# A change to a kernel

A Trainium2 kernel in Tile. Each change is traced through the code before it is run; then its result is given, and at the end why.

## The inputs

From the reference program:

~~~python
D_MODEL = 1024
BATCH = 1
SEQ = 1024
DEPTH = 2
N_MIXERS = 2
CONV_EXPAND = 2
CONV_WIDTH = D_MODEL * CONV_EXPAND
CONV_K = 3
HEAD_DIM = 64
HEADS_PER_GROUP = D_MODEL // HEAD_DIM
DILATED_GROUPS = ((128, 1), (512, 4), (2048, 16))
N_GROUPS = len(DILATED_GROUPS)
ATTN_WIDTH = HEADS_PER_GROUP * HEAD_DIM
QKV_COLS = N_GROUPS * 3 * ATTN_WIDTH
BLOCK = 128
N_BUCKETS = 32
MAX_DISTANCE = 2048
EPS = 1e-6
N_CONV_LAYERS = (DEPTH + 1) // 2
N_ATTN_LAYERS = DEPTH // 2
kernel_name = "hybrid_shortconv_dilated_attn_trunk"
_drawn_inputs = setup_inputs
def setup_inputs(seed: int = 0) -> dict:
    key = jax.random.key(seed)
    ks = jax.random.split(key, 12)
    f32 = jnp.float32
    nc, na = N_CONV_LAYERS, N_ATTN_LAYERS
    x = jax.random.normal(ks[0], (BATCH, SEQ, D_MODEL), f32)
    conv_norm = 1.0 + 0.1 * jax.random.normal(ks[1], (nc, D_MODEL), f32)
    conv_w_in = jax.random.normal(ks[2], (nc, D_MODEL, 4 * CONV_WIDTH), f32) * D_MODEL ** -0.5
    conv_w = jax.random.normal(ks[3], (nc, CONV_K, CONV_WIDTH), f32) * CONV_K ** -0.5
    conv_w_out = jax.random.normal(ks[4], (nc, CONV_WIDTH, D_MODEL), f32) * CONV_WIDTH ** -0.5
    attn_norm = 1.0 + 0.1 * jax.random.normal(ks[5], (na, D_MODEL), f32)
    attn_w_in = jax.random.normal(ks[6], (na, D_MODEL, QKV_COLS + ATTN_WIDTH), f32) * D_MODEL ** -0.5
    attn_q_gain = 1.0 + 0.1 * jax.random.normal(ks[7], (na, N_GROUPS, HEAD_DIM), f32)
    attn_k_gain = 1.0 + 0.1 * jax.random.normal(ks[8], (na, N_GROUPS, HEAD_DIM), f32)
    attn_w_out = jax.random.normal(ks[9], (na, ATTN_WIDTH, D_MODEL), f32) * ATTN_WIDTH ** -0.5
    rel_bias = 0.5 * jax.random.normal(ks[10], (N_BUCKETS, N_GROUPS * HEADS_PER_GROUP), f32)
    return {"x": x, "conv_norm": conv_norm, "conv_w_in": conv_w_in, "conv_w": conv_w,
            "conv_w_out": conv_w_out, "attn_norm": attn_norm, "attn_w_in": attn_w_in,
            "attn_q_gain": attn_q_gain, "attn_k_gain": attn_k_gain, "attn_w_out": attn_w_out,
            "rel_bias": rel_bias}
def setup_inputs(seed=0):
    import zlib
    import numpy as np
    out = dict(_drawn_inputs(seed))
    spreads = {}
    factors = {'attn_norm': 4.017, 'attn_q_gain': 8.0, 'attn_k_gain': 8.0}
    for name, (base, spread) in spreads.items():
        noise = np.random.default_rng([zlib.crc32(name.encode()), seed]).standard_normal(out[name].shape)
        drawn = base * np.exp(spread * noise) if base else spread * noise
        out[name] = __import__('jax').numpy.asarray(drawn.astype(out[name].dtype))
    for name, factor in factors.items():
        out[name] = (out[name] * factor).astype(out[name].dtype)
    return out
~~~

## The kernel

This version passes the check below. Parts that the changes do not touch are left out, as marked.

~~~python
import math
from contextlib import ExitStack
import numpy as np
import concourse.bass as bass
import concourse.tile as tile
from concourse import mybir
from concourse._compat import with_exitstack
F32 = mybir.dt.float32
F32R = mybir.dt.float32r
I32 = mybir.dt.int32
AF = mybir.ActivationFunctionType
OP = mybir.AluOpType
AX = mybir.AxisListType
PSUM = bass.MemoryType.PSUM
DRAM = bass.MemoryType.DRAM
P = 128
D = 1024
S = 1024
KT = D // P
HALF = 512
E = 2048
NE = E // P
H = 16
HP = H // 2
G = 3
EPS = 1e-6
NEG = -1.0e30
@with_exitstack
def trunk(ctx: ExitStack, tc: tile.TileContext, a, out):
    nc = tc.nc
    consts = ctx.enter_context(tc.tile_pool(name="consts", bufs=1))
    dram = ctx.enter_context(tc.tile_pool(name="dram", bufs=1, space=DRAM))
    bigp = ctx.enter_context(tc.tile_pool(name="bigp", bufs=1))
    wp = ctx.enter_context(tc.tile_pool(name="wp", bufs=4))
    def const(name, shape):
        t = consts.tile(shape, F32, name=name)
        nc.gpsimd.dma_start(t, a[name])
        return t
    def load_w(src, n=1024):
        lo = wp.tile([P, 1024], F32R, name="wlo", tag="wlo", bufs=3)[:, :n]
        hi = wp.tile([P, 1024], F32R, name="whi", tag="whi", bufs=3)[:, :n]
        raw = wp.tile([P, 1024], F32, name="wraw", tag="wraw", bufs=2)[:, :n]
        nc.sync.dma_start(raw, src)
        nc.scalar.activation(hi, raw, AF.Copy)
        nc.vector.tensor_tensor(lo, raw, hi.bitcast(F32), op=OP.subtract)
        return hi, lo
    def rsqrt(pool, src, n, name, y=None):
        if y is None:
            y = pool.tile([P, n], F32, name=name, tag=name)
        t = pool.tile([P, n], F32, name=name + "t", tag=name + "t")
        nc.vector.tensor_scalar(y.bitcast(I32), src.bitcast(I32), -0.5, 1597463007.0, op0=OP.mult, op1=OP.add)
        for _ in range(3):
            nc.vector.tensor_tensor(t, y, y, op=OP.mult)
            nc.vector.scalar_tensor_tensor(t, t, -0.5, src, op0=OP.mult, op1=OP.mult)
            nc.vector.scalar_tensor_tensor(y, t, 1.5, y, op0=OP.add, op1=OP.mult)
        return y
    g1 = const("conv_norm", [P, KT])
    ident = const("ident", [P, P])
    ones = consts.tile([P, 1], F32, name="ones")
    nc.gpsimd.memset(ones, 1.0)
    ms2 = consts.tile([P, 24], F32, name="ms2")
    sqacc = consts.tile([P, S], F32, name="sqacc")
    def mean_square(pool, acc, ps, n, view):
        for j in range(n):
            nc.tensor.matmul(ps[:, j:j + 1], view(acc, j), ones, start=True, stop=True)
    bigs = ExitStack()
    big = bigs.enter_context(tc.tile_pool(name="big", bufs=1))
    h = big.tile([P, KT, 2, S], F32R, name="h", tag="big")
    y32 = bigp.tile([P, NE, S], F32, name="y32", tag="big")
    x1d = dram.tile([KT, P, S], F32, name="x1d")
    vecd = dram.tile([G, H, 512], F32, name="vecd")
    sk0 = dram.tile([H, P * 385], F32, name="sk0")
    sk1 = dram.tile([H, P * 385], F32, name="sk1")
    sk2 = dram.tile([H, P * 257], F32, name="sk2")
    szd = dram.tile([HP, P, S], F32, name="szd")
    yd = dram.tile([HP, P, S], F32, name="yd")
    od = dram.tile([HP, S, 2, 132], F32, name="od")
    with tc.tile_pool(name="rp", bufs=1) as rp, tc.tile_pool(name="cps", bufs=7, space=PSUM) as cps, \
            tc.tile_pool(name="cst", bufs=1, space=PSUM) as cst:
        R = rp.tile([P, S], F32, name="R")
        R2 = rp.tile([P, S], F32, name="R2")
        with tc.tile_pool(name="xp", bufs=8) as xp:
            for hf in range(2):
                cs = slice(hf * HALF, hf * HALF + HALF)
                for kt in range(KT):
                    xt = xp.tile([P, HALF], F32, name="xt", tag="xt")
                    (nc.sync if kt % 2 else nc.scalar).dma_start(xt, a["x"][hf, kt])
                    hi, lo = h[:, kt, 0, cs], h[:, kt, 1, cs]
                    nc.scalar.activation(hi, xt, AF.Copy, scale=g1[:, kt:kt + 1])
                    nc.vector.scalar_tensor_tensor(lo, xt, g1[:, kt:kt + 1], hi.bitcast(F32), op0=OP.mult,
                                                   op1=OP.subtract)
                    if kt == 0:
                        nc.scalar.activation(sqacc[:, cs], xt, AF.Square)
                    else:
                        sq = xp.tile([P, HALF], F32, name="sq", tag="sq", bufs=2)
                        nc.scalar.activation(sq, xt, AF.Square)
                        nc.gpsimd.tensor_tensor(sqacc[:, cs], sqacc[:, cs], sq, op=OP.add)
                ps = cst.tile([P, HALF], F32, name="st", tag="st")
                mean_square(xp, sqacc, ps, 4, lambda t, j: t[:, hf * HALF + j * P:hf * HALF + (j + 1) * P])
                ms = xp.tile([P, 4], F32, name="ms", tag="ms")
                nc.vector.tensor_scalar(ms, ps[:, :4], 1.0 / D, EPS, op0=OP.mult, op1=OP.add)
                rt = rsqrt(xp, ms, 4, "rt")
                pb = cst.tile([P, HALF], F32, name="st", tag="st")
                for j in range(4):
                    nc.tensor.transpose(pb[:, j * P:(j + 1) * P], rt[:, j:j + 1].to_broadcast([P, P]), ident)
                nc.scalar.activation(R[:, cs], pb, AF.Copy)
                nc.scalar.activation(R2[:, cs], R[:, cs], AF.Square)
        cw = const("conv_w", [P, NE, 3])
        g2 = const("attn_norm", [P, KT])
        def tables(vp, v):
            if v == 0:
                nc.gpsimd.dma_start(rel[:32], a["rel_bias"])
                nc.gpsimd.memset(rel[32:33], NEG)
            oh = vp.tile([33, 512], F32, name="oh", tag="oh", bufs=1)
            nc.gpsimd.dma_start(oh, a["onehot"][v])
            pv = cst.tile([P, HALF], F32, name="st", tag="st")
            nc.tensor.matmul(pv[:H], rel[:, v * H:(v + 1) * H], oh, start=True, stop=True)
            vs = vp.tile([H, 512], F32, name="vs", tag="vs", bufs=1)
            nc.scalar.activation(vs, pv[:H], AF.Copy)
            nc.gpsimd.dma_start(vecd[v], vs)
        def skew(v, h0):
            sk, w = ((sk0, 384), (sk1, 384), (sk2, 256))[v]
            nc.gpsimd.dma_start(sk[h0:h0 + 4].rearrange("h (i m) -> i h m", m=w + 1)[:, :, :w],
                                vecd[v, h0:h0 + 4][None, :, :w].to_broadcast([P, 4, w]))
        with tc.tile_pool(name="cp", bufs=2) as cp:
            rel = cp.tile([33, G * H], F32, name="rel", tag="rel", bufs=1)
            for e in range(NE):
                if e == 1:
                    for v in range(G):
                        tables(cp, v)
                elif 2 <= e < 14:
                    skew((e - 2) // 4, 4 * ((e - 2) % 4))
                vb = cp.tile([P, 2 + S], F32, name="vb", tag="vb")
                nc.gpsimd.memset(vb[:, 0:2], 0.0)
                us, sz, pB = {}, {}, {}
                W = {}
                def unit(k, hf):
                    cs = slice(hf * HALF, hf * HALF + HALF)
                    if k not in W:
                        W[k] = load_w(a["conv_w_in"][e, k])
                    whi, wlo = W[k]
                    ps = cps.tile([P, HALF], F32, name="pp", tag="pp")
                    for kt in range(KT):
                        ws = slice(kt * P, kt * P + P)
                        nc.tensor.matmul(ps, whi[:, ws], h[:, kt, 0, cs], start=(kt == 0), stop=False)
                        nc.tensor.matmul(ps, whi[:, ws], h[:, kt, 1, cs], start=False, stop=False)
                        nc.tensor.matmul(ps, wlo[:, ws], h[:, kt, 0, cs], start=False, stop=(kt == KT - 1))
                    if k == 0:
                        us[hf] = cp.tile([P, HALF], F32, name="us", tag="us")
                        nc.vector.tensor_tensor(us[hf], ps, R2[:, cs], op=OP.mult)
                    elif k == 1:
                        nc.vector.tensor_tensor(vb[:, 2 + hf * HALF:2 + hf * HALF + HALF], ps, us[hf], op=OP.mult)
                    elif k == 2:
                        zs = cp.tile([P, HALF], F32, name="zs", tag="zs")
                        nc.vector.tensor_tensor(zs, ps, R[:, cs], op=OP.mult)
                        sz[hf] = cp.tile([P, HALF], F32, name="sz", tag="sz")
                        nc.scalar.activation(sz[hf], zs, AF.Silu)
                        nc.gpsimd.tensor_tensor(sz[hf], sz[hf], R[:, cs], op=OP.mult)
                    else:
                        t = cp.tile([P, HALF], F32, name="t", tag="t")
                        o = hf * HALF
                        nc.scalar.activation(t, vb[:, o:o + HALF], AF.Copy, scale=cw[:, e, 0:1])
                        nc.vector.scalar_tensor_tensor(t, vb[:, o + 1:o + 1 + HALF], cw[:, e, 1:2], t, op0=OP.mult,
                                                       op1=OP.add)
                        nc.vector.scalar_tensor_tensor(t, vb[:, o + 2:o + 2 + HALF], cw[:, e, 2:3], t, op0=OP.mult,
                                                       op1=OP.add)
                        nc.vector.tensor_tensor(t, ps, t, op=OP.mult)
                        nc.gpsimd.tensor_tensor(y32[:, e, cs], t, sz[hf], op=OP.mult)
                if e == 0:
                    order = [(k, hf) for ks in ((0, 1), (2, 3)) for hf in range(2) for k in ks]
                else:
                    order = [(k, hf) for k in range(4) for hf in range(2)]
                for k, hf in order:
                    unit(k, hf)
    yhl = big.tile([P, NE, 2, HALF], F32R, name="yhl", tag="big")
    with tc.tile_pool(name="ops", bufs=7, space=PSUM) as ops, tc.tile_pool(name="op", bufs=3) as op, \
            tc.tile_pool(name="x1p", bufs=10) as x1p:
        x1t = {}
        h1 = None
        def split(hf):
            cs = slice(hf * HALF, hf * HALF + HALF)
            for kt in range(NE):
                hi, lo = yhl[:, kt, 0], yhl[:, kt, 1]
                nc.scalar.activation(hi, y32[:, kt, cs], AF.Copy)
                nc.vector.tensor_tensor(lo, y32[:, kt, cs], hi.bitcast(F32), op=OP.subtract)
        def make_h1(hf, dt):
            cs = slice(hf * HALF, hf * HALF + HALF)
            hi, lo = h1[:, dt, 0, cs], h1[:, dt, 1, cs]
            nc.scalar.activation(hi, x1t[hf, dt], AF.Copy, scale=g2[:, dt:dt + 1])
            nc.vector.scalar_tensor_tensor(lo, x1t[hf, dt], g2[:, dt:dt + 1], hi.bitcast(F32), op0=OP.mult,
                                           op1=OP.subtract)
        for hf in range(2):
            cs = slice(hf * HALF, hf * HALF + HALF)
            split(hf)
            if hf == 1:
                h1 = bigp.tile([P, KT, 2, S], F32R, name="h1", tag="big")
                for dt in range(KT):
                    make_h1(0, dt)
            for dt in range(KT):
                xt = op.tile([P, HALF], F32, name="xr", tag="xr")
                nc.gpsimd.dma_start(xt, a["x"][hf, dt])
                ps = ops.tile([P, HALF], F32, name="pp", tag="pp")
# ... lines 203 to 210 left out
                x1 = x1p.tile([P, HALF], F32, name="x1", tag="x1")
# ... lines 212 to 216 left out
                else:
                    sq = op.tile([P, HALF], F32, name="sq", tag="sq", bufs=2)
# ... lines 219 to 224 left out
    gain = const("gain", [P, G, 2])
    nc.vector.tensor_scalar(gain[:, :, 0:1], gain[:, :, 0:1], 0.125, None, op0=OP.mult)
    rtok = consts.tile([P, 24], F32, name="rtok")
    er2 = consts.tile([P, 32], F32, name="er2")
    with tc.tile_pool(name="pp", bufs=3, space=PSUM) as pp, tc.tile_pool(name="sp", bufs=2, space=PSUM) as sp, \
            tc.tile_pool(name="ptp", bufs=1, space=PSUM) as ptp, tc.tile_pool(name="opp", bufs=2, space=PSUM) as opp, \
            tc.tile_pool(name="ap", bufs=2) as ap, tc.tile_pool(name="sm", bufs=2) as sm, \
            tc.manual_schedule(engines={mybir.EngineType.PE}):
        def temp(shape):
            t = ap.tile(shape, F32, name="tmp", tag="tmp", bufs=4)
            return t
        def raw_tile():
            t = ap.tile([P, HALF], F32, name="raw", tag="raw", bufs=4)
            return t
        def qk_tile(dt):
            t = ap.tile([P, S], dt, name="qk", tag="qk", bufs=10)
            return t
        R1 = sqacc
        def stats():
            ps = pp.tile([P, HALF], F32, name="pp", tag="pp")
            for g in range(G):
                mean_square(sm, sqacc, ps[:, 8 * g:], 8, lambda t, j: blk(t, g, j))
            nc.vector.tensor_scalar(ms2, ps[:, :24], 1.0 / D, EPS, op0=OP.mult, op1=OP.add)
            rsqrt(sm, ms2, 24, "rt", rtok)
            for hf in range(2):
                pb = pp.tile([P, HALF], F32, name="pp", tag="pp")
                for j in range(4):
                    b = hf * 4 + j
                    nc.tensor.transpose(pb[:, j * P:(j + 1) * P], rtok[:, b:b + 1].to_broadcast([P, P]), ident)
                nc.scalar.activation(R1[:, hf * HALF:(hf + 1) * HALF], pb, AF.Copy)
                pb2 = pp.tile([P, HALF], F32, name="pp", tag="pp")
                for j in range(4):
                    b = hf * 4 + j
                    nc.tensor.transpose(pb2[:, j * P:(j + 1) * P], ms2[:, b:b + 1].to_broadcast([P, P]), ident)
                mt = temp([P, HALF])
                nc.vector.transpose(mt.rearrange("p (c q) -> p c q", q=32), pb2.rearrange("p (c q) -> p c q", q=32))
                nc.vector.tensor_scalar(er2[:, hf * 16:(hf + 1) * 16],
                                        mt.rearrange("p (c q) -> p c q", q=32)[:, :, 0], EPS, None, op0=OP.mult)
        def blk(t, g, b):
            if g == 0:
                return t[:, b * P:(b + 1) * P]
            if g == 1:
                return t.rearrange("p (n s c) -> p c n s", n=2, c=4)[:, b // 2, b % 2]
            return t.rearrange("p (i r) -> p r i", r=8)[:, b]
        items = []
        marks = {}
        def item(load=None):
            it = {"load": load, "thunks": [], "w": None}
            items.append(it)
            return it
        def project(it, load, hfs, done):
            it = item(load) if it is None else it
            def kt_step(hf, kt):
                cs = slice(hf * HALF, hf * HALF + HALF)
                whi, wlo = it["w"]
                if kt == 0:
                    it["ps"] = pp.tile([P, HALF], F32, name="pp", tag="pp")
                ps = it["ps"]
                ws = slice(kt * P, kt * P + P)
                nc.tensor.matmul(ps, whi[:, ws], h1[:, kt, 0, cs], start=(kt == 0), stop=False)
                nc.tensor.matmul(ps, whi[:, ws], h1[:, kt, 1, cs], start=False, stop=False)
                nc.tensor.matmul(ps, wlo[:, ws], h1[:, kt, 0, cs], start=False, stop=(kt == KT - 1))
                if kt == KT - 1:
                    done(hf, ps)
            for hf in hfs:
                for kt in range(KT):
                    it["thunks"].append((0.645, lambda hf=hf, kt=kt: kt_step(hf, kt)))
        def proj_z(hp):
            def done(hf, ps):
                cs = slice(hf * HALF, hf * HALF + HALF)
                zs = temp([P, HALF])
                nc.vector.tensor_tensor(zs, ps, R1[:, cs], op=OP.mult)
                nc.scalar.activation(zs, zs, AF.Silu)
                nc.gpsimd.dma_start(szd[hp, :, cs], zs)
            project(None, lambda: load_w(a["wz"][hp]), (0, 1), done)
        QK = {}
        def proj_qk(hp, g):
            u = {}
            def done(which):
                def f(hf, ps):
                    if "st" not in u:
                        u["st"] = sm.tile([P, 2, 32], F32, name="st", tag="st")
                    raw = raw_tile()
                    u[which, hf] = raw
                    nc.scalar.activation(raw, ps, AF.Copy, scale=gain[:, g, which:which + 1])
                    sq = temp([P, HALF])
                    nc.scalar.activation(sq, ps, AF.Square)
                    nc.vector.tensor_reduce(out=u["st"][:, which, hf * 16:(hf + 1) * 16],
                                            in_=sq.rearrange("p (c q) -> p c q", q=32), op=OP.add, axis=AX.X,
                                            apply_transpose=True)
                return f
            for which in range(2):
                project(None, lambda which=which: load_w(a["wqk"][hp, g, which]), (0, 1), done(which))
            def norm():
                pst = pp.tile([P, HALF], F32, name="pp", tag="pp")
                nc.tensor.matmul(pst[:, :64], swap, u["st"].rearrange("p w c -> p (w c)"), start=True, stop=True)
                ag = sm.tile([P, 2, 32], F32, name="ag", tag="ag")
                nc.vector.scalar_tensor_tensor(ag, pst[:, :64].rearrange("p (w c) -> p w c", w=2), 1.0 / 64,
                                               er2[:, None, :].to_broadcast([P, 2, 32]), op0=OP.mult, op1=OP.add)
                ri = rsqrt(sm, ag.rearrange("p w c -> p (w c)"), 64, "ri")
                if g == 2:
                    t = [qk_tile(F32), qk_tile(F32)]
                else:
                    t = [qk_tile(F32R) for _ in range(5)]
                    q0, q1, ql, k0, k1 = t
                    q0f, q1f, k0f, k1f = (x.bitcast(F32) for x in (q0, q1, k0, k1))
                QK[hp, g] = t
                lo, up = slice(0, 64), slice(64, 128)
                for which in range(2):
                    for hf in range(2):
                        cs = slice(hf * HALF, hf * HALF + HALF)
                        raw = u[which, hf]
                        rb = temp([P, HALF])
                        nc.vector.transpose(rb.rearrange("p (c q) -> p c q", q=32),
                                            ri[:, which * 32 + hf * 16:which * 32 + (hf + 1) * 16, None]
                                            .to_broadcast([P, 16, 32]))
                        if g == 2:
                            nc.gpsimd.tensor_tensor(t[which][:, cs], raw, rb, op=OP.mult)
                            continue
                        nc.gpsimd.tensor_tensor(raw, raw, rb, op=OP.mult)
                        if which == 0:
                            nc.scalar.activation(q0[lo, cs], raw[lo], AF.Copy)
                            nc.scalar.activation(q0[up, cs], raw[lo], AF.Copy)
                            nc.scalar.activation(q1[lo, cs], raw[up], AF.Copy)
                            nc.scalar.activation(q1[up, cs], raw[up], AF.Copy)
                            nc.vector.tensor_tensor(ql[lo, cs], raw[lo], q0f[lo, cs], op=OP.subtract)
                            nc.vector.tensor_tensor(ql[up, cs], raw[up], q1f[up, cs], op=OP.subtract)
                        else:
                            nc.scalar.activation(k0[lo, cs], raw[lo], AF.Copy)
                            nc.scalar.activation(k1[up, cs], raw[up], AF.Copy)
                            nc.vector.tensor_tensor(k0[up, cs], raw[lo], k0f[lo, cs], op=OP.subtract)
                            nc.vector.tensor_tensor(k1[lo, cs], raw[up], k1f[up, cs], op=OP.subtract)
            return norm
        VS = {}
        def proj_v(quad, g):
            it = item(lambda: (load_w(a["wv"][quad, g, 0]), load_w(a["wv"][quad, g, 1])))
            wide = {}
            def step(b, kt):
                if (quad, g) not in VS:
                    VS[quad, g] = ap.tile([P, 8, 256], F32, name="V", tag="V")
                V = VS[quad, g]
                if b % 2 == 0 and kt == 0:
                    wide["ps"] = pp.tile([P, 2, 256], F32, name="pp", tag="pp")
                ps = wide["ps"][:, b % 2]
                whi, wlo = it["w"][kt // 4]
                ws = slice((kt % 4) * 256, (kt % 4) * 256 + 256)
                hs, hl = blk(h1[:, kt, 0], g, b), blk(h1[:, kt, 1], g, b)
                nc.tensor.matmul(ps, hs, whi[:, ws], start=(kt == 0), stop=False)
                nc.tensor.matmul(ps, hs, wlo[:, ws], start=False, stop=False)
                nc.tensor.matmul(ps, hl, whi[:, ws], start=False, stop=(kt == KT - 1))
                if kt == KT - 1 and b % 2:
                    for j in (b - 1, b):
                        nc.scalar.activation(V[:, j], wide["ps"][:, j % 2], AF.Copy,
                                             scale=rtok[:, 8 * g + j:8 * g + j + 1])
            for b in range(8):
                for kt in range(KT):
                    it["thunks"].append((0.325, lambda b=b, kt=kt: step(b, kt)))
        flip = [0]
        def copy(dst, src):
            flip[0] += 1
            if flip[0] % 2:
                nc.vector.tensor_copy(dst, src)
            else:
                nc.scalar.activation(dst, src, AF.Copy)
        def attention(hp, g):
# ... lines 390 to 392 left out
            def begin():
# ... lines 394 to 396 left out
                for s in range(2):
                    b0 = ap.tile([P, 256], F32, name="bt", tag="bt", bufs=4)
# ... lines 399 to 402 left out
                if g == 2:
                    u["or"] = ap.tile([P, 8, 2, 132], F32, name="or", tag="or", bufs=1)
                    nc.gpsimd.dma_start(u["or"], od[hp].rearrange("(i r) g e -> i r g e", r=8))
                    u["sz"] = ap.tile([P, S], F32, name="sz", tag="sz")
                    nc.gpsimd.dma_start(u["sz"], szd[hp])
                u["nl"] = sm.tile([P, 8, 4], F32, name="nl", tag="nl", bufs=3)
            def nml(j, s):
                return u["nl"][:, j, s:s + 1], u["nl"][:, j, 2 + s:3 + s]
            def make(s, js, po_new, po_last, first):
                st = {}
                hs = lo if s == 0 else up
                def A():
# ... lines 415 to 417 left out
                    ps = sp.tile([P, 4, P], F32, name="ps", tag="ps")
                    xs = ap.tile([P, 4, P], F32, name="xs", tag="xs")
# ... lines 420 to 449 left out
                def B():
                    pt = ptp.tile([P, 4, P], F32, name="pt", tag="pt")
                    n = len(st["c"])
                    for i, c in enumerate(st["c"]):
                        nc.tensor.transpose(pt[:, i], st["xs"][:, c[0]], ident)
                    pts = ap.tile([P, 4, P], F32, name="pts", tag="pts")
                    copy(pts[:, :n], pt[:, :n])
                    st["pts"] = pts
                def C():
                    if po_new:
                        u["po"] = opp.tile([P, 4, P], F32, name="po", tag="po")
                    po = u["po"]
                    V = VS[quad, g]
                    c0 = (hp % 2) * 128 + 64 * s
                    for i, (x, j, vb, f, l) in enumerate(st["c"]):
                        nc.tensor.matmul(po[:, j % 4, 64 * s:64 * s + 64], st["pts"][:, i], V[:, vb, c0:c0 + 64],
                                         start=f, stop=l)
                    if po_last:
                        finish(js[-1] // 4)
                return [A, B, C]
            def finish(q):
                if g < 2:
                    ow = ap.tile([P, 4, 132], F32, name="ow", tag="ow", bufs=1)
# ... lines 473 to 483 left out
                f = sm.tile([P, 4, 3, 2], F32, name="f", tag="f")
                den = sm.tile([P, 4, 3, 2], F32, name="den", tag="den")
                mx = sm.tile([P, 4, 1, 2], F32, name="mx", tag="mx")
# ... lines 487 to 499 left out
                def weigh(eng, o, i, w):
                    eng.tensor_tensor(o, i, f[:, :, w, :, None].to_broadcast([P, 4, 2, 64]), op=OP.mult)
# ... lines 502 to 507 left out
            def D(q):
                pt = ptp.tile([P, 4, P], F32, name="pt", tag="pt")
                for rr in range(4):
                    nc.tensor.transpose(pt[:, rr], u["oa", q][:, rr].rearrange("p s e -> p (s e)"), ident)
                yv = u["sz"].rearrange("p (i r) -> p r i", r=8)[:, 4 * q:4 * q + 4]
                nc.vector.tensor_tensor(yv, pt, yv, op=OP.mult)
                if q == 1:
                    nc.gpsimd.dma_start(yd[hp], u["sz"])
            steps = []
            for q in range(2):
                for s in range(2):
                    for js in ([[4 * q, 4 * q + 1, 4 * q + 2, 4 * q + 3]] if g == 2 else
                               [[4 * q, 4 * q + 1], [4 * q + 2, 4 * q + 3]]):
                        first = not steps
                        po_new = s == 0 and js[0] == 4 * q
                        po_last = s == 1 and js[-1] == 4 * q + 3
                        steps.append(make(s, js, po_new, po_last, first))
                        if g == 2 and po_last:
                            steps[-1] += [lambda: None, lambda q=q: D(q)]
            return steps
        units = []
        for quad in range(4):
            for g in range(G):
                for hp in (2 * quad, 2 * quad + 1):
                    units.append((hp, g))
        pending = None
        for n, (hp, g) in enumerate(units):
            norm = proj_qk(hp, g)
            if pending is not None:
                items[pending[0]]["thunks"].insert(4 if pending[2] else 8, (0.15, pending[1]))
            pending = (len(items), norm, hp % 2 == 1)
            if hp % 2 == 0:
                proj_v(hp // 2, g)
            if n == 0:
                items[1]["thunks"].append((1.0, stats))
                for i in range(HP):
                    proj_z(i)
            marks[hp, g] = len(items)
        items.append({"load": None, "thunks": [(0.15, pending[1])], "w": None})
        y2 = {}
        def split_y(kt):
            if not y2:
                y2[-1] = bigp.tile([P, KT, 2, S], F32R, name="y2", tag="big")
            hl = y2[-1][:, kt]
            for hf in range(2):
                cs = slice(hf * HALF, hf * HALF + HALF)
                yt = raw_tile()
                nc.sync.dma_start(yt, yd[kt, :, cs])
                nc.scalar.activation(hl[:, 0, cs], yt, AF.Copy)
                nc.vector.tensor_tensor(hl[:, 1, cs], yt, hl[:, 0, cs].bitcast(F32), op=OP.subtract)
        part = {}
        def out1(dt):
            it = item(lambda: load_w(a["wo1"][dt], 768))
            def step(hf, kt):
                cs = slice(hf * HALF, hf * HALF + HALF)
                if dt == 0 and hf == 0 and kt == 0:
                    for i in range(6):
                        split_y(i)
                if hf == 0 and kt == 0:
                    part[dt] = qk_tile(F32)
                    nc.gpsimd.dma_start(part[dt], x1d[dt])
                whi, wlo = it["w"]
                if kt == 0:
                    it["ps"] = pp.tile([P, HALF], F32, name="pp", tag="pp")
                ps = it["ps"]
                ws = slice(kt * P, kt * P + P)
                hl = y2[-1][:, kt]
                nc.tensor.matmul(ps, whi[:, ws], hl[:, 0, cs], start=(kt == 0), stop=False)
                nc.tensor.matmul(ps, whi[:, ws], hl[:, 1, cs], start=False, stop=False)
                nc.tensor.matmul(ps, wlo[:, ws], hl[:, 0, cs], start=False, stop=(kt == 5))
                if kt == 5:
                    nc.vector.tensor_tensor(part[dt][:, cs], ps, part[dt][:, cs], op=OP.add)
            for hf in range(2):
                for kt in range(6):
                    it["thunks"].append((0.645, lambda hf=hf, kt=kt: step(hf, kt)))
        for dt in range(KT):
            out1(dt)
        flat = []
        ends = {}
        for n, it in enumerate(items):
            if n == 0:
                flat.append((0, lambda it=it: it.update(w=it["load"]())))
            if n + 1 < len(items) and items[n + 1]["load"]:
                flat.append((0, lambda nx=items[n + 1]: nx.update(w=nx["load"]())))
            flat += it["thunks"]
            for k, v in marks.items():
                if v == n:
                    ends[k] = sum(c for c, _ in flat)
        pos = [0, 0.0]
        def fill(to):
            while pos[0] < len(flat) and pos[1] < to:
                c, f = flat[pos[0]]
                f()
                pos[0] += 1
                pos[1] += c
        LEAD = 8.0
        steps = []
        total = sum(c for c, _ in flat)
        for n, un in enumerate(units):
            st = attention(*un)
            t0 = ends[un] + LEAD
            t1 = ends[units[n + 1]] + LEAD if n + 1 < len(units) else t0 + 24.0
            for i, x in enumerate(st):
                steps.append((t0 + (t1 - t0) * i / len(st), (t1 - t0) / len(st), x))
        for k in range(len(steps) + 4):
            for lag in range(5):
                if 0 <= k - lag < len(steps) and lag < len(steps[k - lag][2]):
                    if k < len(steps):
                        fill(steps[k][0] + steps[k][1] * lag / 3)
                    steps[k - lag][2][lag]()
        fill(1e9)
        split_y(6)
        split_y(7)
        w2 = [load_w(a["wo2"][i]) for i in range(2)]
        for dt in range(KT):
            ws = slice(dt * P, dt * P + P)
            for hf in range(2):
                cs = slice(hf * HALF, hf * HALF + HALF)
                ps = pp.tile([P, HALF], F32, name="pp", tag="pp")
                for i in range(2):
                    hl = y2[-1][:, 6 + i]
                    nc.tensor.matmul(ps, w2[i][0][:, ws], hl[:, 0, cs], start=(i == 0), stop=False)
                    nc.tensor.matmul(ps, w2[i][0][:, ws], hl[:, 1, cs], start=False, stop=False)
                    nc.tensor.matmul(ps, w2[i][1][:, ws], hl[:, 0, cs], start=False, stop=(i == 1))
                nc.vector.tensor_tensor(part[dt][:, cs], ps, part[dt][:, cs], op=OP.add)
                nc.sync.dma_start(out[dt, :, cs], part[dt][:, cs])
def t5_bucket(dist):
    d = np.maximum(dist, 1).astype(np.float32)
    large = 16 + (np.log(d / np.float32(16)) / np.float32(math.log(2048 / 16)) * np.float32(16)).astype(np.int32)
    return np.where(dist < 16, dist, np.minimum(large, 31))
def onehots():
    oh = np.zeros((G, 33, 512), np.float32)
    m = np.arange(512)
    n = 127 - m
    for v, (step, dil, ok) in enumerate([
            (255 - m, 1, m < 383),
            (255 - m, 4, m < 383),
            (n // 2, 16, (m < 255) & (n % 2 == 0))]):
        ok = ok & (step >= 0) & (step <= 128)
        row = np.where(ok, t5_bucket(np.clip(step, 0, 128) * dil), 32)
        oh[v, row, m] = 1.0
    return oh
def blocks(w, kt, n):
    k, c = w.shape
    return np.ascontiguousarray(w.reshape(k // (kt * P), kt, P, c // n, n).transpose(3, 0, 2, 1, 4)
                                .reshape(c // n, k // (kt * P), P, kt * n))
def kernel(x, conv_norm, conv_w_in, conv_w, conv_w_out, attn_norm, attn_w_in, attn_q_gain, attn_k_gain, attn_w_out,
# ... lines 655 to 666 left out
    arrays = {
# ... lines 668 to 678 left out
        "gain": f(np.tile(np.stack([np.asarray(attn_q_gain)[0], np.asarray(attn_k_gain)[0]], 1), (1, 1, 2))
# ... lines 680 to 686 left out
    args = {n: nc.dram_tensor(f"in_{n}", v.shape, mybir.dt.from_np(v.dtype), kind="ExternalInput").ap()
            for n, v in arrays.items()}
    o = nc.dram_tensor("out_x", (KT, P, S), F32, kind="ExternalOutput").ap()
# ... lines 690 to 694 left out
~~~

## The check

Each version is built for the chip and then run in the instruction-level simulator with its race detector on. The run must end, and the outputs must be finite and agree with the reference within bounds. A version can fail by a data race, a semaphore race, a deadlock, NaN or inf, wrong values, a read of memory that it has not written, or a refusal by the build. The simulator fills memory that was never written with NaN and refuses most reads of bytes that still belong to an earlier tile. Tile gives a tile its slot at its first write; tiles of one tag take their slots in the order in which the code first writes them, while other ready work may be reordered; a deadlock over slots is found when the kernel is built. The race detector takes semaphore waits and drains, with what follows from them, as order. Queue order serves between TensorE's matmuls and transposes, except in the row-tile case below; on another engine it does not order a compute instruction's write after an earlier compute instruction's read, whatever the distance. It also counts as data races, when nothing orders them, two engines on one PSUM bank and 32-partition quadrant, reads included; two matmuls from different row tiles of one tiling mode into one bank and quadrant; and two Pool instructions in which different Q7 cores both read or both write the same 16 partitions, the cores being counted from each operand's start partition. A wait on an engine's compute instruction covers its earlier compute instructions. Most reads of SBUF or PSUM bytes last written under another tensor's name are refused, padding included.

## Change 1, to the kernel above

~~~diff
--- before.py
+++ after.py
@@ -79,32 +79,33 @@
             tc.tile_pool(name="cst", bufs=1, space=PSUM) as cst:
         R = rp.tile([P, S], F32, name="R")
         R2 = rp.tile([P, S], F32, name="R2")
-        with tc.tile_pool(name="xp", bufs=8) as xp:
-            for hf in range(2):
-                cs = slice(hf * HALF, hf * HALF + HALF)
-                for kt in range(KT):
-                    xt = xp.tile([P, HALF], F32, name="xt", tag="xt")
-                    (nc.sync if kt % 2 else nc.scalar).dma_start(xt, a["x"][hf, kt])
-                    hi, lo = h[:, kt, 0, cs], h[:, kt, 1, cs]
-                    nc.scalar.activation(hi, xt, AF.Copy, scale=g1[:, kt:kt + 1])
-                    nc.vector.scalar_tensor_tensor(lo, xt, g1[:, kt:kt + 1], hi.bitcast(F32), op0=OP.mult,
-                                                   op1=OP.subtract)
-                    if kt == 0:
-                        nc.scalar.activation(sqacc[:, cs], xt, AF.Square)
-                    else:
-                        sq = xp.tile([P, HALF], F32, name="sq", tag="sq", bufs=2)
-                        nc.scalar.activation(sq, xt, AF.Square)
-                        nc.gpsimd.tensor_tensor(sqacc[:, cs], sqacc[:, cs], sq, op=OP.add)
-                ps = cst.tile([P, HALF], F32, name="st", tag="st")
-                mean_square(xp, sqacc, ps, 4, lambda t, j: t[:, hf * HALF + j * P:hf * HALF + (j + 1) * P])
-                ms = xp.tile([P, 4], F32, name="ms", tag="ms")
-                nc.vector.tensor_scalar(ms, ps[:, :4], 1.0 / D, EPS, op0=OP.mult, op1=OP.add)
-                rt = rsqrt(xp, ms, 4, "rt")
-                pb = cst.tile([P, HALF], F32, name="st", tag="st")
-                for j in range(4):
-                    nc.tensor.transpose(pb[:, j * P:(j + 1) * P], rt[:, j:j + 1].to_broadcast([P, P]), ident)
-                nc.scalar.activation(R[:, cs], pb, AF.Copy)
-                nc.scalar.activation(R2[:, cs], R[:, cs], AF.Square)
+        def load_x(hf):
+            cs = slice(hf * HALF, hf * HALF + HALF)
+            for kt in range(KT):
+                xt = y32[:, 8 + kt, cs]
+                nc.sync.dma_start(xt, a["x"][hf, kt])
+                hi, lo = h[:, kt, 0, cs], h[:, kt, 1, cs]
+                nc.scalar.activation(hi, xt, AF.Copy, scale=g1[:, kt:kt + 1])
+                nc.vector.scalar_tensor_tensor(lo, xt, g1[:, kt:kt + 1], hi.bitcast(F32), op0=OP.mult,
+                                               op1=OP.subtract)
+                if kt == 0:
+                    nc.scalar.activation(sqacc[:, cs], xt, AF.Square)
+                else:
+                    sq = cp.tile([P, HALF], F32, name="sq", tag="us")
+                    nc.scalar.activation(sq, xt, AF.Square)
+                    nc.gpsimd.tensor_tensor(sqacc[:, cs], sqacc[:, cs], sq, op=OP.add)
+        def row_stats(hf):
+            cs = slice(hf * HALF, hf * HALF + HALF)
+            ps = cst.tile([P, HALF], F32, name="st", tag="st")
+            mean_square(cp, sqacc, ps, 4, lambda t, j: t[:, hf * HALF + j * P:hf * HALF + (j + 1) * P])
+            ms = cp.tile([P, 4], F32, name="ms", tag="ms")
+            nc.vector.tensor_scalar(ms, ps[:, :4], 1.0 / D, EPS, op0=OP.mult, op1=OP.add)
+            rt = rsqrt(cp, ms, 4, "rt")
+            pb = cst.tile([P, HALF], F32, name="st", tag="st")
+            for j in range(4):
+                nc.tensor.transpose(pb[:, j * P:(j + 1) * P], rt[:, j:j + 1].to_broadcast([P, P]), ident)
+            nc.scalar.activation(R[:, cs], pb, AF.Copy)
+            nc.scalar.activation(R2[:, cs], R[:, cs], AF.Square)
         cw = const("conv_w", [P, NE, 3])
         g2 = const("attn_norm", [P, KT])
         def tables(vp, v):
@@ -135,6 +136,8 @@
                 us, sz, pB = {}, {}, {}
                 W = {}
                 def unit(k, hf):
+                    evac(k, hf, products(k, hf))
+                def products(k, hf):
                     cs = slice(hf * HALF, hf * HALF + HALF)
                     if k not in W:
                         W[k] = load_w(a["conv_w_in"][e, k])
@@ -145,6 +148,9 @@
                         nc.tensor.matmul(ps, whi[:, ws], h[:, kt, 0, cs], start=(kt == 0), stop=False)
                         nc.tensor.matmul(ps, whi[:, ws], h[:, kt, 1, cs], start=False, stop=False)
                         nc.tensor.matmul(ps, wlo[:, ws], h[:, kt, 0, cs], start=False, stop=(kt == KT - 1))
+                    return ps
+                def evac(k, hf, ps):
+                    cs = slice(hf * HALF, hf * HALF + HALF)
                     if k == 0:
                         us[hf] = cp.tile([P, HALF], F32, name="us", tag="us")
                         nc.vector.tensor_tensor(us[hf], ps, R2[:, cs], op=OP.mult)
@@ -167,11 +173,18 @@
                         nc.vector.tensor_tensor(t, ps, t, op=OP.mult)
                         nc.gpsimd.tensor_tensor(y32[:, e, cs], t, sz[hf], op=OP.mult)
                 if e == 0:
-                    order = [(k, hf) for ks in ((0, 1), (2, 3)) for hf in range(2) for k in ks]
+                    for hf in range(2):
+                        load_x(hf)
+                        ps = {k: products(k, hf) for k in range(3)}
+                        row_stats(hf)
+                        for k in range(3):
+                            evac(k, hf, ps[k])
+                    unit(3, 0)
+                    unit(3, 1)
                 else:
-                    order = [(k, hf) for k in range(4) for hf in range(2)]
-                for k, hf in order:
-                    unit(k, hf)
+                    for k in range(4):
+                        for hf in range(2):
+                            unit(k, hf)
     yhl = big.tile([P, NE, 2, HALF], F32R, name="yhl", tag="big")
     with tc.tile_pool(name="ops", bufs=7, space=PSUM) as ops, tc.tile_pool(name="op", bufs=3) as op, \
             tc.tile_pool(name="x1p", bufs=10) as x1p:
@@ -246,6 +259,7 @@
                 mean_square(sm, sqacc, ps[:, 8 * g:], 8, lambda t, j: blk(t, g, j))
             nc.vector.tensor_scalar(ms2, ps[:, :24], 1.0 / D, EPS, op0=OP.mult, op1=OP.add)
             rsqrt(sm, ms2, 24, "rt", rtok)
+        def spread():
             for hf in range(2):
                 pb = pp.tile([P, HALF], F32, name="pp", tag="pp")
                 for j in range(4):
@@ -321,40 +335,36 @@
                 ag = sm.tile([P, 2, 32], F32, name="ag", tag="ag")
                 nc.vector.scalar_tensor_tensor(ag, pst[:, :64].rearrange("p (w c) -> p w c", w=2), 1.0 / 64,
                                                er2[:, None, :].to_broadcast([P, 2, 32]), op0=OP.mult, op1=OP.add)
-                ri = rsqrt(sm, ag.rearrange("p w c -> p (w c)"), 64, "ri")
+                u["ri"] = rsqrt(sm, ag.rearrange("p w c -> p (w c)"), 64, "ri")
+                QK[hp, g] = [qk_tile(F32) for _ in range(2)] if g == 2 else [qk_tile(F32R) for _ in range(5)]
+            def scale(which, hf):
+                lo, up = slice(0, 64), slice(64, 128)
+                t = QK[hp, g]
+                cs = slice(hf * HALF, hf * HALF + HALF)
+                raw = u[which, hf]
+                rb = temp([P, HALF])
+                nc.vector.transpose(rb.rearrange("p (c q) -> p c q", q=32),
+                                    u["ri"][:, which * 32 + hf * 16:which * 32 + (hf + 1) * 16, None]
+                                    .to_broadcast([P, 16, 32]))
                 if g == 2:
-                    t = [qk_tile(F32), qk_tile(F32)]
+                    nc.gpsimd.tensor_tensor(t[which][:, cs], raw, rb, op=OP.mult)
+                    return
+                q0, q1, ql, k0, k1 = t
+                q0f, q1f, k0f, k1f = (x.bitcast(F32) for x in (q0, q1, k0, k1))
+                nc.gpsimd.tensor_tensor(raw, raw, rb, op=OP.mult)
+                if which == 0:
+                    nc.scalar.activation(q0[lo, cs], raw[lo], AF.Copy)
+                    nc.scalar.activation(q0[up, cs], raw[lo], AF.Copy)
+                    nc.scalar.activation(q1[lo, cs], raw[up], AF.Copy)
+                    nc.scalar.activation(q1[up, cs], raw[up], AF.Copy)
+                    nc.vector.tensor_tensor(ql[lo, cs], raw[lo], q0f[lo, cs], op=OP.subtract)
+                    nc.vector.tensor_tensor(ql[up, cs], raw[up], q1f[up, cs], op=OP.subtract)
                 else:
-                    t = [qk_tile(F32R) for _ in range(5)]
-                    q0, q1, ql, k0, k1 = t
-                    q0f, q1f, k0f, k1f = (x.bitcast(F32) for x in (q0, q1, k0, k1))
-                QK[hp, g] = t
-                lo, up = slice(0, 64), slice(64, 128)
-                for which in range(2):
-                    for hf in range(2):
-                        cs = slice(hf * HALF, hf * HALF + HALF)
-                        raw = u[which, hf]
-                        rb = temp([P, HALF])
-                        nc.vector.transpose(rb.rearrange("p (c q) -> p c q", q=32),
-                                            ri[:, which * 32 + hf * 16:which * 32 + (hf + 1) * 16, None]
-                                            .to_broadcast([P, 16, 32]))
-                        if g == 2:
-                            nc.gpsimd.tensor_tensor(t[which][:, cs], raw, rb, op=OP.mult)
-                            continue
-                        nc.gpsimd.tensor_tensor(raw, raw, rb, op=OP.mult)
-                        if which == 0:
-                            nc.scalar.activation(q0[lo, cs], raw[lo], AF.Copy)
-                            nc.scalar.activation(q0[up, cs], raw[lo], AF.Copy)
-                            nc.scalar.activation(q1[lo, cs], raw[up], AF.Copy)
-                            nc.scalar.activation(q1[up, cs], raw[up], AF.Copy)
-                            nc.vector.tensor_tensor(ql[lo, cs], raw[lo], q0f[lo, cs], op=OP.subtract)
-                            nc.vector.tensor_tensor(ql[up, cs], raw[up], q1f[up, cs], op=OP.subtract)
-                        else:
-                            nc.scalar.activation(k0[lo, cs], raw[lo], AF.Copy)
-                            nc.scalar.activation(k1[up, cs], raw[up], AF.Copy)
-                            nc.vector.tensor_tensor(k0[up, cs], raw[lo], k0f[lo, cs], op=OP.subtract)
-                            nc.vector.tensor_tensor(k1[lo, cs], raw[up], k1f[up, cs], op=OP.subtract)
-            return norm
+                    nc.scalar.activation(k0[lo, cs], raw[lo], AF.Copy)
+                    nc.scalar.activation(k1[up, cs], raw[up], AF.Copy)
+                    nc.vector.tensor_tensor(k0[up, cs], raw[lo], k0f[lo, cs], op=OP.subtract)
+                    nc.vector.tensor_tensor(k1[lo, cs], raw[up], k1f[up, cs], op=OP.subtract)
+            return [norm] + [lambda w=w, hf=hf: scale(w, hf) for hf in range(2) for w in range(2)]
         VS = {}
         def proj_v(quad, g):
             it = item(lambda: (load_w(a["wv"][quad, g, 0]), load_w(a["wv"][quad, g, 1])))
@@ -530,20 +540,23 @@
             for g in range(G):
                 for hp in (2 * quad, 2 * quad + 1):
                     units.append((hp, g))
+        def place(th, fs, gap):
+            for i, f in enumerate(fs):
+                th.insert((i + 1) * (gap - 1) + i, (0.15 if i == 0 else 0.0, f))
         pending = None
         for n, (hp, g) in enumerate(units):
             norm = proj_qk(hp, g)
             if pending is not None:
-                items[pending[0]]["thunks"].insert(4 if pending[2] else 8, (0.15, pending[1]))
+                place(items[pending[0]]["thunks"], pending[1], 4 if pending[2] else 8)
             pending = (len(items), norm, hp % 2 == 1)
             if hp % 2 == 0:
                 proj_v(hp // 2, g)
             if n == 0:
-                items[1]["thunks"].append((1.0, stats))
+                items[1]["thunks"].insert(4, (5.0, stats))
+                items[1]["thunks"].append((2.0, spread))
                 for i in range(HP):
                     proj_z(i)
             marks[hp, g] = len(items)
-        items.append({"load": None, "thunks": [(0.15, pending[1])], "w": None})
         y2 = {}
         def split_y(kt):
             if not y2:
@@ -580,8 +593,11 @@
             for hf in range(2):
                 for kt in range(6):
                     it["thunks"].append((0.645, lambda hf=hf, kt=kt: step(hf, kt)))
+        tail = len(items)
         for dt in range(KT):
             out1(dt)
+        place(items[tail]["thunks"], pending[1], 2)
+        items[tail]["thunks"].insert(0, (6.0, lambda: None))
         flat = []
         ends = {}
         for n, it in enumerate(items):
@@ -600,7 +616,7 @@
                 f()
                 pos[0] += 1
                 pos[1] += c
-        LEAD = 8.0
+        LEAD = 14.0
         steps = []
         total = sum(c for c, _ in flat)
         for n, un in enumerate(units):
@@ -614,7 +630,8 @@
                 if 0 <= k - lag < len(steps) and lag < len(steps[k - lag][2]):
                     if k < len(steps):
                         fill(steps[k][0] + steps[k][1] * lag / 3)
-                    steps[k - lag][2][lag]()
+                    with tc.high_priority(offset=400):
+                        steps[k - lag][2][lag]()
         fill(1e9)
         split_y(6)
         split_y(7)
~~~

### Trace

1. The hunks, in order.
 - The x load moves from pool `xp` into `load_x`. It stages in `y32[:, 8 + kt, cs]`, with `sq` on tag "us" of `cp`. The statistics become `row_stats`, using `cst` and new small tags ms, rt and rtt in `cp`.
 - `unit` splits into `products` and `evac`. At `e == 0` three products precede `row_stats`, then three evacuations.
 - `stats` splits into `stats` and `spread`.
 - `norm` splits into `norm` plus four `scale` thunks, touching tags raw, tmp and qk.
 - `place` inserts those thunks. `stats` goes to index 4 of `items[1]` and `spread` to its end. The separate final norm item is removed.
 - The last unit's norm list goes into `items[tail]`, the item of `out1(0)`, with gap 2 and a 6.0 dummy in front.
 - `LEAD` becomes 14, and attention steps get a raised priority.

2. Staging in `y32`. The DMA writes `y32[:, 8..15, cs]`, and the two `activation` calls and `scalar_tensor_tensor` read the same tile under its own name. Does the later `nc.gpsimd.tensor_tensor(y32[:, e, cs], ...)` at e = 8 collide? It is a tracked write after reads of one tile, so Tile places the waits. At e = 0 the kernel writes row 0, which is not a staging row.

3. Tag "us" has two slots of 2048 bytes. First writes run: seven `sq`, `us[0]`, seven `sq`, `us[1]`. Each `sq` is freed by its Pool add. `us[0]` is freed by `evac(1, 0)`, which needs `products(1, 0)` and `row_stats(0)`, both written before the second half's `sq` tiles. No cycle appears here.

4. Weights at e = 0. `W[0..2]` fill the three slots of wlo and whi and are held for both halves. `unit(3, 0)` loads the fourth, taking the slot of `W[0]`, last read by `products(0, 1)`, which is already written. PSUM: three products per half, at most six of seven "pp" slots, plus one "st" bank, so eight in all. "st" alternates ps, pb: ps is freed by the `tensor_scalar` into `ms`. `sz[0]`, `sz[1]` use both slots until `unit(3, ...)`, which is enough. `vb` is written by both `evac(1, hf)` calls before `unit(3, ...)` reads it.

5. Space: `cp` gains six 32-byte slots, while `xp` goes away. The growth is small.

6. Stats. Items 0 and 1 are the projections of (0, 0), and item 2 is its V. `stats` writes `ms2` and `rtok` inside item 1, and `spread` at its end overwrites `sqacc` as `R1` and writes `er2`. V's copies read `rtok` in item 2, norm reads `er2` there, and `proj_z` reads `R1` from item 3. Every reader follows its writer. In `pp` (three slots) the projection's open tile plus one for `stats` fit.

7. Ordinary placement. With gap 8 in V's 64 thunks, the indices are 7, 15, 23, 31, 39, all before the next projection. With gap 4 in a 16-thunk projection they are 3, 7, 11, 15, 19: norm after 3 projection thunks and scales after 6, 9, 12 and 15. The question is whether the next unit's raw tiles (four slots) find room. Its first raw is written in the eighth thunk, after `scale(0, 0)` has freed the first raw. Its second is in the sixteenth, after all four scales. That works, and the margin is one slot at the first point.
 The qk tiles are first written q0, q1, ql in `scale(0, 0)` and k0, k1 in `scale(1, 0)`, which is creation order. Attention starts at `ends[un] + LEAD`, past the item that carries the scales.

8. Last unit (7, 2). After the loop `pending` holds its norm list, and `hp` is odd, so no V item follows. The only placement is `place(items[tail]["thunks"], pending[1], 2)`. The insertion index is `(i + 1) * (gap - 1) + i`: 1, 3, 5, 7, 9. The list becomes step(0,0), norm, step(0,1), scale, step(0,2), scale and so on. The later `insert(0, (6.0, lambda: None))` adds only a dummy. So `step(0, 0)` of `out1(0)` runs before norm.

9. What does that first step do? With `dt == 0 and hf == 0 and kt == 0` it calls `split_y(i)` for i = 0..5. Each call takes two tiles by `yt = raw_tile()`, from tag raw with `bufs=4`. How many raw slots are live then? The four `done` calls of unit (7, 2) filled `u[0,0]`, `u[0,1]`, `u[1,0]`, `u[1,1]`, and their readers are `nc.gpsimd.tensor_tensor(t[which][:, cs], raw, rb, op=OP.mult)` in the four scales, all placed later. All four slots are held and `split_y(0)` finds none. Before the change a norm item stood in front of `out1(0)`, and its scaling freed them.

10. Could the scales be scheduled ahead of the DMA into `yt`? They do not depend on it directly, and other engines may reorder ready work. Following the chain: scale reads `u["ri"]`, from `ag`, from `pst`, written by `nc.tensor.matmul(pst[:, :64], swap, ...)` in norm. The PE is under `tc.manual_schedule(engines={mybir.EngineType.PE})`, so its instructions keep code order. Ahead of that matmul stand the three matmuls of `step(0, 0)`, which read `hl[:, 0, cs]` and `hl[:, 1, cs]` of `y2[-1][:, 0]`. Those bytes come from `split_y(0)`: activation and subtract on `yt`, whose DMA needs a raw slot.
 The cycle closes: raw slot ← scale ← norm's PE matmul ← `step(0, 0)` on PE ← `y2` row 0 ← `yt` ← raw slot. No other raw tile can be freed, since all four belong to (7, 2).

11. Can `fill` change this order? It advances `pos[0]` one by one through `flat`, so costs and `LEAD` only shift attention steps relative to it. Raised priority on attention steps frees no raw tile either.

12. Remaining places. `split_y(0..5)` reads `yd[0..5]`. Attention of (5, 2) is emitted well before `out1(0)`, so those writes precede. `y2` takes the `h1` slot, and all `h1` readers lie in earlier items. The left-out parts of `attention`, `begin`, `finish` and `make` do not show a raw user, and none could release tiles of (7, 2) before its scales.

13. Weighing. The front half, the statistics and the ordinary placements close. The tail cycle rests on slot counts and fixed PE order, so it holds on every schedule and should be found while building, before any simulated race or value could appear. The forecast is a deadlock over the raw slots.

Verdict before the run: it deadlocks (chance of passing: 3 in 100).

### Result

The version deadlocked.

~~~text
DeadlockException: Deadlock detected!
Tile raw_16839 (needed by I-16840, InstDMACopy from kernel.py::568) is waiting for a slot of tag 'raw' (without tag= or offset=, a tile's tag is its name) of pool 'ap' (bufs=4); all of that tag's slots are held by raw_16630, raw_16679, raw_16739, raw_16789.
Tile whi_17066 (needed by I-17069, InstActivation from kernel.py::44) is waiting for a slot of tag 'whi' (without tag= or offset=, a tile's tag is its name) of pool 'wp' (bufs=3); all of that tag's slots are held by whi_16685, whi_16795, whi_16992.
Tile wraw_17266 (needed by I-17267, InstDMACopy from kernel.py::43) is waiting for a slot of tag 'wraw' (without tag= or offset=, a tile's tag is its name) of pool 'wp' (bufs=2); all of that tag's slots are held by wraw_17067, wraw_17185.
If the tiles on a line above must be live at the same time, raise bufs= for their tag or give some of them another tag.
  line 707, in kernel: with tile.TileContext(nc) as tc:
~~~

## Trying a fix

Steps 8 to 10 found this fault. The DMA at line 568 in `split_y` needs raw_16839, while raw_16630, raw_16679, raw_16739 and raw_16789 hold tag 'raw' (bufs=4). Gap 2 set it off; norm and all four scales must precede `step(0, 0)`.

~~~diff
--- before.py
+++ after.py
@@ -597,5 +597,5 @@
         for dt in range(KT):
             out1(dt)
-        place(items[tail]["thunks"], pending[1], 2)
+        place(items[tail]["thunks"], pending[1], 1)
         items[tail]["thunks"].insert(0, (6.0, lambda: None))
         flat = []
~~~

With gap 1 the insertion indices are 0 to 4, so norm's matmul and the four scales stand before the first `split_y`, and the 6.0 dummy stays in front. The four raw slots then free without waiting for `y2`. The qk tag holds at most two tiles of (7, 2) plus eight `part` tiles once earlier units end, which fits ten. The remaining risk is a race or slot fault that the build stop hid; the counts found none. Chance of passing: 87 in 100.

The patched version passed the check.

The run confirms that with gap 1 the build orders every instruction and the values agree; the patched version was not run on a chip. The patch cures the fault for the check. It gives up the interleaving of the last norm and scales with the steps of `out1(0)`. "norm and all four scales must precede" is too strong: the printed chain needs only norm's matmul ahead on TensorE; placing only that ahead was not tested.

## Why change 1 failed

The rule that decides the case: under `tc.manual_schedule` a TensorE instruction cannot wait for a slot that is freed only through a later TensorE instruction. It comes from the fixed code order and the `bufs=4` of tag `raw`. Before the change, the separate norm item ahead of `out1(0)` protected these lines. The stalled `whi` and `wraw` tiles are likely later weight loads backed up behind the same cycle.

On a chip. The build stops while the instructions are being ordered, so no program exists and nothing reaches a chip.

The trace in hindsight. The forecast of a deadlock was right, and steps 8 to 10 decided it. Step 12 rests partly on left-out lines, for users of `raw` in `attention`, `begin`, `finish` and `make`. The failing build alone does not test steps 2 to 7 for races or values. The patched version keeps those lines, and its pass clears, under the check, the `y32` staging, the "us" slots, the PSUM count, the moved `stats` and the ordinary placements as they stand together; no run tested any of them alone.

To carry over. When deferred thunks are interleaved into another item's list under a manual TensorE order, write out the resulting list. Check that no earlier step needs a slot that only a later thunk frees, when that thunk depends on a later matmul.
